# Gated-linear-attention stage: PSUM bank of the filler matmuls issued between the state products

A Trainium2 kernel in raw Bass, reviewed for correctness before it was run.

## The reference

~~~python
import jax, jax.numpy as jnp
from jax import lax
import numpy as np
D_MODEL = 1024
BATCH = 1
SEQ = 1024
DEPTH = 1
DEC_BATCH = 8
DEC_SEQ = 4
PAST_LEN = 1024
PAGE_SIZE = 128
NSA_HEADS = 8
NSA_GROUPS = 2
NSA_HPG = NSA_HEADS // NSA_GROUPS
HEAD_DIM = 64
CMP_STRIDE = 16
CMP_LEN = 2 * CMP_STRIDE
CMP_HID = HEAD_DIM
SLC_BLOCK = 64
N_SEL = 16
WINDOW = 512
Q_BLOCK = 128
GLA_HEADS = 4
GLA_DK = 64
GLA_DV = 128
GLA_GATE_RANK = 16
GLA_TAU = 16.0
GLA_CHUNK = 64
D_FF = -(-8 * D_MODEL // (3 * 256)) * 256
EPS = 1e-6
NSA_Q = NSA_HEADS * HEAD_DIM
NSA_KV = 2 * NSA_GROUPS * HEAD_DIM
NSA_GATE = 3 * NSA_HEADS
GLA_QK = GLA_HEADS * GLA_DK
GLA_V = GLA_HEADS * GLA_DV
SPLIT_SIZES = (NSA_Q, NSA_KV, NSA_KV, NSA_KV, NSA_GATE, GLA_QK, GLA_QK, GLA_V, GLA_GATE_RANK, GLA_V, 2 * D_MODEL)
SPLIT_POINTS = tuple(int(s) for s in np.cumsum(SPLIT_SIZES)[:-1])
D_IN = sum(SPLIT_SIZES)
kernel_name = 'hybrid_nsa_gla_adaln_decoder_step'
def rmsnorm(x, g):
    xf = x.astype(jnp.float32)
    y = xf * lax.rsqrt(jnp.mean(xf * xf, axis=-1, keepdims=True) + EPS)
    return (y * g.astype(jnp.float32)).astype(x.dtype)
def masked_softmax(s, valid):
    s = jnp.where(valid, s.astype(jnp.float32), -jnp.inf)
    m = jnp.max(s, axis=-1, keepdims=True)
    m = jnp.where(jnp.isfinite(m), m, 0.0)
    e = jnp.exp(s - m)
    d = jnp.sum(e, axis=-1, keepdims=True)
    return e / jnp.where(d > 0, d, 1.0)
def compress(kv, w1, b1, w2, pe):
    B, L = kv.shape[:2]
    n_chunk = L // CMP_STRIDE
    ch = kv[:, :n_chunk * CMP_STRIDE].reshape(B, n_chunk, CMP_STRIDE, NSA_GROUPS, HEAD_DIM)
    w1r = w1.reshape(CMP_LEN, HEAD_DIM, CMP_HID)
    first = jnp.einsum('bnpgd,pdh->bngh', ch + pe[:CMP_STRIDE, None, :], w1r[:CMP_STRIDE])
    second = jnp.einsum('bnpgd,pdh->bngh', ch + pe[CMP_STRIDE:, None, :], w1r[CMP_STRIDE:])
    hid = jax.nn.gelu(first[:, :-1] + second[:, 1:] + b1)
    return jnp.einsum('bngh,hd->bngd', hid, w2)
def overlap_matrix(n_cmp, n_slc):
    n = jnp.arange(n_cmp)[:, None] * CMP_STRIDE
    j = jnp.arange(n_slc)[None, :] * SLC_BLOCK
    return ((n < j + SLC_BLOCK) & (n + CMP_LEN > j)).astype(jnp.float32)
def nsa_core(q, qpos, ck, cv, gather_slc, n_slc, wk, wv, wpos):
    B, T = q.shape[:2]
    n_cmp = ck.shape[1]
    s = jnp.einsum('btghd,bngd->btghn', q, ck)
    cvalid = (jnp.arange(n_cmp) * CMP_STRIDE + CMP_LEN)[None, :] <= qpos[:, None] + 1
    p = masked_softmax(s, cvalid[None, :, None, None, :])
    o_cmp = jnp.einsum('btghn,bngd->btghd', p.astype(cv.dtype), cv)
    imp = jnp.einsum('btgn,nj->btgj', p.sum(axis=3), overlap_matrix(n_cmp, n_slc))
    j = jnp.arange(n_slc)[None, :]
    cur = (qpos // SLC_BLOCK)[:, None]
    forced = ((j == 0) | (j == cur) | (j == cur - 1))[None, :, None, :]
    causal = (j <= cur)[None, :, None, :]
    score = jnp.where(forced, jnp.inf, jnp.where(causal, imp, -jnp.inf))
    _, idx = lax.top_k(score, min(N_SEL, n_slc))
    sk, sv = gather_slc(idx)
    kpos = idx[..., None] * SLC_BLOCK + jnp.arange(SLC_BLOCK)
    svalid = (kpos <= qpos[None, :, None, None, None]).reshape(B, T, NSA_GROUPS, 1, -1)
    s = jnp.einsum('btghd,btgkrd->btghkr', q, sk).reshape(B, T, NSA_GROUPS, NSA_HPG, -1)
    p = masked_softmax(s, svalid)
    o_slc = jnp.einsum('btghm,btgmd->btghd', p.astype(sv.dtype), sv.reshape(B, T, NSA_GROUPS, -1, HEAD_DIM))
    s = jnp.einsum('btghd,bsgd->btghs', q, wk)
    dist = qpos[:, None] - wpos[None, :]
    wvalid = (dist >= 0) & (dist < WINDOW) & (wpos >= 0)[None, :]
    p = masked_softmax(s, wvalid[None, :, None, None, :])
    o_win = jnp.einsum('btghs,bsgd->btghd', p.astype(wv.dtype), wv)
    return o_cmp, o_slc, o_win
def nsa_prompt(q, kv_c, kv_s, kv_w, cmpk, cmpv):
    B, L = q.shape[:2]
    ck = compress(kv_c[:, :, 0], *cmpk)
    cv = compress(kv_c[:, :, 1], *cmpv)
    n_slc = L // SLC_BLOCK
    blocks = kv_s.reshape(B, n_slc, SLC_BLOCK, 2, NSA_GROUPS, HEAD_DIM)
    bi = jnp.arange(B)[:, None, None, None]
    gi = jnp.arange(NSA_GROUPS)[None, None, :, None]
    def gather(idx):
        blk = blocks[bi, idx, :, :, gi, :]
        return blk[..., 0, :], blk[..., 1, :]
    win = jnp.pad(kv_w, ((0, 0), (WINDOW, 0), (0, 0), (0, 0), (0, 0)))
    def one_block(i):
        t0 = i * Q_BLOCK
        qb = lax.dynamic_slice_in_dim(q, t0, Q_BLOCK, axis=1)
        wb = lax.dynamic_slice_in_dim(win, t0, WINDOW + Q_BLOCK, axis=1)
        qpos = t0 + jnp.arange(Q_BLOCK)
        wpos = t0 - WINDOW + jnp.arange(WINDOW + Q_BLOCK)
        return nsa_core(qb, qpos, ck, cv, gather, n_slc, wb[:, :, 0], wb[:, :, 1], wpos)
    outs = lax.map(one_block, jnp.arange(L // Q_BLOCK))
    return tuple(o.swapaxes(0, 1).reshape(q.shape) for o in outs)
def nsa_sample(q, kv_c, kv_s, kv_w, cache_c, cache_s, win_buf, page_table, cmpk, cmpv):
    Bd, S = q.shape[:2]
    P = page_table.shape[1] * PAGE_SIZE
    past_c = cache_c[page_table].reshape(Bd, P, 2, NSA_GROUPS, HEAD_DIM)
    full_c = jnp.concatenate([past_c, kv_c], axis=1)
    ck = compress(full_c[:, :, 0], *cmpk)
    cv = compress(full_c[:, :, 1], *cmpv)
    n_slc = -(-(P + S) // SLC_BLOCK)
    nb_past = P // SLC_BLOCK
    nb_new = n_slc - nb_past
    new_blocks = jnp.pad(kv_s, ((0, 0), (0, nb_new * SLC_BLOCK - S), (0, 0), (0, 0), (0, 0)))
    new_blocks = new_blocks.reshape(Bd, nb_new, SLC_BLOCK, 2, NSA_GROUPS, HEAD_DIM)
    bi = jnp.arange(Bd)[:, None, None, None]
    gi = jnp.arange(NSA_GROUPS)[None, None, :, None]
    r = jnp.arange(SLC_BLOCK)
    def gather(idx):
        start = jnp.minimum(idx, nb_past - 1) * SLC_BLOCK
        phys = page_table[bi, start // PAGE_SIZE]
        past = cache_s[phys[..., None], (start % PAGE_SIZE)[..., None] + r, :, gi[..., None], :]
        new = new_blocks[bi, jnp.clip(idx - nb_past, 0, nb_new - 1), :, :, gi, :]
        blk = jnp.where((idx < nb_past)[..., None, None, None], past, new)
        return blk[..., 0, :], blk[..., 1, :]
    w_buf = win_buf.shape[1]
    wkv = jnp.concatenate([win_buf, kv_w], axis=1)
    wpos = P - w_buf + jnp.arange(w_buf + S)
    qpos = P + jnp.arange(S)
    outs = nsa_core(q, qpos, ck, cv, gather, n_slc, wkv[:, :, 0], wkv[:, :, 1], wpos)
    return outs, wkv[:, S:]
def gla_chunk(s0, q, k, v, lg):
    C = q.shape[1]
    b = jnp.cumsum(lg, axis=1)
    o_inter = jnp.einsum('bthk,bhkv->bthv', q * jnp.exp(b), s0)
    tri = (jnp.arange(C)[:, None] >= jnp.arange(C)[None, :])[None, :, :, None, None]
    dec = jnp.exp(jnp.where(tri, b[:, :, None] - b[:, None, :], -jnp.inf))
    a = jnp.einsum('bthk,btshk,bshk->btsh', q, dec, k)
    o_intra = jnp.einsum('btsh,bshv->bthv', a, v)
    b_last = b[:, -1]
    s_new = jnp.exp(b_last)[..., None] * s0 + jnp.einsum('bshk,bshv->bhkv', k * jnp.exp(b_last[:, None] - b), v)
    return s_new, o_inter + o_intra
def gla_scan(s0, q, k, v, lg):
    B, L = q.shape[:2]
    C = GLA_CHUNK if L % GLA_CHUNK == 0 else L
    n = L // C
    def chunks(a):
        return jnp.moveaxis(a.astype(jnp.float32).reshape((B, n, C) + a.shape[2:]), 1, 0)
    def step(s, inp):
        return gla_chunk(s, *inp)
    s_fin, o = lax.scan(step, s0, (chunks(q), chunks(k), chunks(v), chunks(lg)))
    return s_fin, jnp.moveaxis(o, 0, 1).reshape(B, L, GLA_HEADS, GLA_DV)
def block_forward(x, c, core, w_ada, b_ada, g_pre_mix, g_post_mix, w_in, w_gla_a2, b_gla_a, gla_norm_g,
                  w_nsa_o, w_gla_o, w_out, g_pre_ffn, g_post_ffn, w_ff_gate, w_ff_up, w_ff_down):
    B, L, _ = x.shape
    mod = (c @ w_ada + b_ada)[:, None, :]
    sh1, sc1, ga1, sh2, sc2, ga2 = jnp.split(mod, 6, axis=-1)
    h = rmsnorm(x, g_pre_mix) * (1 + sc1) + sh1
    z = h @ w_in
    q_n, kv_c, kv_s, kv_w, g_n, q_g, k_g, v_g, a_g, r_g, m_g = jnp.split(z, SPLIT_POINTS, axis=-1)
    q_n = (q_n * HEAD_DIM ** -0.5).reshape(B, L, NSA_GROUPS, NSA_HPG, HEAD_DIM)
    kv_c = kv_c.reshape(B, L, 2, NSA_GROUPS, HEAD_DIM)
    kv_s = kv_s.reshape(B, L, 2, NSA_GROUPS, HEAD_DIM)
    kv_w = kv_w.reshape(B, L, 2, NSA_GROUPS, HEAD_DIM)
    q_g = (q_g * GLA_DK ** -0.5).reshape(B, L, GLA_HEADS, GLA_DK)
    k_g = k_g.reshape(B, L, GLA_HEADS, GLA_DK)
    v_g = v_g.reshape(B, L, GLA_HEADS, GLA_DV)
    lg = (jax.nn.log_sigmoid((a_g @ w_gla_a2 + b_gla_a).astype(jnp.float32)) / GLA_TAU).reshape(B, L, GLA_HEADS, GLA_DK)
    o_cmp, o_slc, o_win, o_gla, states = core(q_n, kv_c, kv_s, kv_w, q_g, k_g, v_g, lg)
    gates = jax.nn.sigmoid(g_n).reshape(B, L, 3, NSA_GROUPS, NSA_HPG, 1)
    o_nsa = gates[:, :, 0] * o_cmp + gates[:, :, 1] * o_slc + gates[:, :, 2] * o_win
    y_a = o_nsa.reshape(B, L, NSA_Q) @ w_nsa_o
    o_gla = rmsnorm(o_gla.astype(x.dtype), gla_norm_g) * jax.nn.silu(r_g.reshape(B, L, GLA_HEADS, GLA_DV))
    y_b = o_gla.reshape(B, L, GLA_V) @ w_gla_o
    m_a, m_b = jnp.split(jax.nn.sigmoid(m_g), 2, axis=-1)
    mix = (m_a * y_a + m_b * y_b) @ w_out
    x = x + ga1 * rmsnorm(mix, g_post_mix)
    h = rmsnorm(x, g_pre_ffn) * (1 + sc2) + sh2
    f = (jax.nn.silu(h @ w_ff_gate) * (h @ w_ff_up)) @ w_ff_down
    x = x + ga2 * rmsnorm(f, g_post_ffn)
    return x, states
def setup_inputs(seed: int = 0) -> dict:
    key = jax.random.key(seed)
    keys = list(jax.random.split(key, 48))
    def nrm(shape, scale):
        return jax.random.normal(keys.pop(), shape, jnp.float32) * scale
    def gain(shape):
        return 1.0 + nrm(shape, 0.02)
    D = D_MODEL
    n_pages = PAST_LEN // PAGE_SIZE
    n_used = DEC_BATCH * n_pages
    n_pool = n_used + max(1, n_used // 4)
    page_table = jax.random.permutation(keys.pop(), n_pool)[:n_used].reshape(DEC_BATCH, n_pages).astype(jnp.int32)
    w_buf = min(WINDOW, PAST_LEN)
    cmp_in = CMP_LEN * HEAD_DIM
    return {
        'x_prompt': nrm((BATCH, SEQ, D), 1.0),
        'x_sample': nrm((DEC_BATCH, DEC_SEQ, D), 1.0),
        'cache_cmp_kv': nrm((DEPTH, n_pool, PAGE_SIZE, 2, NSA_GROUPS, HEAD_DIM), 1.0),
        'cache_slc_kv': nrm((DEPTH, n_pool, PAGE_SIZE, 2, NSA_GROUPS, HEAD_DIM), 1.0),
        'state_win_kv': nrm((DEPTH, DEC_BATCH, w_buf, 2, NSA_GROUPS, HEAD_DIM), 1.0),
        'state_gla': nrm((DEPTH, DEC_BATCH, GLA_HEADS, GLA_DK, GLA_DV), 0.5),
        'page_table': page_table,
        'c_prompt': nrm((BATCH, D), 1.0),
        'c_sample': nrm((DEC_BATCH, D), 1.0),
        'w_ada': nrm((DEPTH, D, 6 * D), 0.3 * D ** -0.5),
        'b_ada': nrm((DEPTH, 6 * D), 0.02),
        'g_pre_mix': gain((DEPTH, D)),
        'g_post_mix': gain((DEPTH, D)),
        'w_in': nrm((DEPTH, D, D_IN), D ** -0.5),
        'cmp_w1_k': nrm((DEPTH, cmp_in, CMP_HID), cmp_in ** -0.5),
        'cmp_b1_k': nrm((DEPTH, CMP_HID), 0.02),
        'cmp_w2_k': nrm((DEPTH, CMP_HID, HEAD_DIM), CMP_HID ** -0.5),
        'cmp_pe_k': nrm((DEPTH, CMP_LEN, HEAD_DIM), 0.1),
        'cmp_w1_v': nrm((DEPTH, cmp_in, CMP_HID), cmp_in ** -0.5),
        'cmp_b1_v': nrm((DEPTH, CMP_HID), 0.02),
        'cmp_w2_v': nrm((DEPTH, CMP_HID, HEAD_DIM), CMP_HID ** -0.5),
        'cmp_pe_v': nrm((DEPTH, CMP_LEN, HEAD_DIM), 0.1),
        'w_gla_a2': nrm((DEPTH, GLA_GATE_RANK, GLA_QK), GLA_GATE_RANK ** -0.5),
        'b_gla_a': nrm((DEPTH, GLA_QK), 0.02),
        'gla_norm_g': gain((DEPTH, GLA_DV)),
        'w_nsa_o': nrm((DEPTH, NSA_Q, D), NSA_Q ** -0.5),
        'w_gla_o': nrm((DEPTH, GLA_V, D), GLA_V ** -0.5),
        'w_out': nrm((DEPTH, D, D), D ** -0.5),
        'g_pre_ffn': gain((DEPTH, D)),
        'g_post_ffn': gain((DEPTH, D)),
        'w_ff_gate': nrm((DEPTH, D, D_FF), D ** -0.5),
        'w_ff_up': nrm((DEPTH, D, D_FF), D ** -0.5),
        'w_ff_down': nrm((DEPTH, D_FF, D), D_FF ** -0.5),
    }
def reference(x_prompt, x_sample, cache_cmp_kv, cache_slc_kv, state_win_kv, state_gla, page_table,
              c_prompt, c_sample, w_ada, b_ada, g_pre_mix, g_post_mix, w_in,
              cmp_w1_k, cmp_b1_k, cmp_w2_k, cmp_pe_k, cmp_w1_v, cmp_b1_v, cmp_w2_v, cmp_pe_v,
              w_gla_a2, b_gla_a, gla_norm_g, w_nsa_o, w_gla_o, w_out, g_pre_ffn, g_post_ffn,
              w_ff_gate, w_ff_up, w_ff_down):
    collected = [[] for _ in range(8)]
    yp, ys = x_prompt, x_sample
    for l in range(DEPTH):
        cmpk = (cmp_w1_k[l], cmp_b1_k[l], cmp_w2_k[l], cmp_pe_k[l])
        cmpv = (cmp_w1_v[l], cmp_b1_v[l], cmp_w2_v[l], cmp_pe_v[l])
        def prompt_core(q_n, kv_c, kv_s, kv_w, q_g, k_g, v_g, lg, cmpk=cmpk, cmpv=cmpv):
            o_cmp, o_slc, o_win = nsa_prompt(q_n, kv_c, kv_s, kv_w, cmpk, cmpv)
            s0 = jnp.zeros((q_g.shape[0], GLA_HEADS, GLA_DK, GLA_DV), jnp.float32)
            s_fin, o_gla = gla_scan(s0, q_g, k_g, v_g, lg)
            L = kv_w.shape[1]
            keep = min(WINDOW, L)
            return o_cmp, o_slc, o_win, o_gla, (kv_c, kv_s, kv_w[:, L - keep:], s_fin.astype(state_gla.dtype))
        def sample_core(q_n, kv_c, kv_s, kv_w, q_g, k_g, v_g, lg, l=l, cmpk=cmpk, cmpv=cmpv):
            (o_cmp, o_slc, o_win), win_new = nsa_sample(q_n, kv_c, kv_s, kv_w, cache_cmp_kv[l], cache_slc_kv[l],
                                                        state_win_kv[l], page_table, cmpk, cmpv)
            s_fin, o_gla = gla_scan(state_gla[l].astype(jnp.float32), q_g, k_g, v_g, lg)
            return o_cmp, o_slc, o_win, o_gla, (kv_c, kv_s, win_new, s_fin.astype(state_gla.dtype))
        lw = (w_ada[l], b_ada[l], g_pre_mix[l], g_post_mix[l], w_in[l], w_gla_a2[l], b_gla_a[l], gla_norm_g[l],
              w_nsa_o[l], w_gla_o[l], w_out[l], g_pre_ffn[l], g_post_ffn[l], w_ff_gate[l], w_ff_up[l], w_ff_down[l])
        yp, st_p = block_forward(yp, c_prompt, prompt_core, *lw)
        ys, st_s = block_forward(ys, c_sample, sample_core, *lw)
        for i in range(4):
            collected[2 * i].append(st_p[i])
            collected[2 * i + 1].append(st_s[i])
    cmp_p, cmp_s, slc_p, slc_s, win_p, win_s, gla_p, gla_s = [jnp.stack(c) for c in collected]
    return (yp, ys, cmp_p, cmp_s, slc_p, slc_s, win_p, win_s, gla_p, gla_s)
_drawn_inputs = setup_inputs
def setup_inputs(seed=0):
    import zlib
    import numpy as np
    out = dict(_drawn_inputs(seed))
    spreads = {}
    factors = {'cache_slc_kv': 3.959,
     'g_post_mix': 8.0,
     'cmp_w1_k': 2.68,
     'cmp_b1_k': 24.746,
     'cmp_pe_k': 8.0,
     'cmp_b1_v': 37.751,
     'cmp_pe_v': 4.621,
     'b_gla_a': 5.35,
     'gla_norm_g': 8.0,
     'g_pre_ffn': 20.138,
     'g_post_ffn': 34.065}
    for name, (base, spread) in spreads.items():
        noise = np.random.default_rng([zlib.crc32(name.encode()), seed]).standard_normal(out[name].shape)
        drawn = base * np.exp(spread * noise) if base else spread * noise
        out[name] = __import__('jax').numpy.asarray(drawn.astype(out[name].dtype))
    for name, factor in factors.items():
        out[name] = (out[name] * factor).astype(out[name].dtype)
    return out
~~~

## The kernel before

This version failed with a data race:

~~~text
PsumBankConflict: PSUM bank conflict (core 0): DVE READ(ps) and the earlier PE WRITE(ps) both use PSUM bank 3, partitions 0-31, and nothing orders them: the earlier instruction is PE instruction #1295 and engine DVE is only synchronized with PE instructions through #1292. Two engines may not access one 2048-byte PSUM bank within the same 32-partition quadrant at the same time, reads included and whether or not their bytes overlap (here partitions 0-127 on PE and 0-31 on DVE): the bank is one single-ported RAM per partition and the hardware does not arbitrate. On trn2 the NEFF runs to completion and NRT reports TRAINIUM_NC_ERROR_TYPE_PSUM_COLLISION (NRT_EXEC_COMPLETED_WITH_ERR, code 1004), a colliding read can return corrupted data and a colliding Activation or DVE write is mostly dropped; measured for every pairing of a PE write, an Activation read or write and a DVE read or write in one block, clean across quadrants and across banks. Order the two with a semaphore wait, or put them on different banks. (neuron-cc's scheduler fences such pairs, in a pass concourse does not run; Tile serializes the accesses to each PSUM bank.)
Prior Instruction I-3545 :  PE Matmult out=[dt.float32@ps_set+1536:[[4096, 128], [1, 128]]] in=[dt.float32@ident_set:[[128, 128], [1, 128]], dt.float32@ident_set:[[128, 128], [1, 128]]] start_tensor_calc=True stop_tensor_calc=True tile_size=(128, 128) tile_position=(0, 0) 
[cut]
~~~

Parts that the change does not touch are left out, as marked.

~~~python
from contextlib import ExitStack
import numpy as np
import concourse.bacc as bacc
import concourse.bass as bass
from concourse import mybir
from concourse.bass_utils import run_bass_kernel_spmd
F32 = mybir.dt.float32
I32 = mybir.dt.int32
ALU = mybir.AluOpType
ACT = mybir.ActivationFunctionType
X = mybir.AxisListType.X
P = 128
D = 1024
KD = D // P
SEQ = 1024
QT = SEQ // P
NB = 8
DS = 4
ST = NB * DS
T = SEQ + ST
TT = QT + 1
NW = T // 3
NN = 3
PAST = 1024
PAGE = 128
NPAGE = PAST // PAGE
WIN = 512
HD = 64
HP = 4
GD = 2 * HD
GDK = 64
GDV = 128
GH = 4
RANK = 16
CH = 64
DFF = 2816
KF = DFF // P
NCOND = 1 + NB
EPS = 1e-6
NEG = -1e30
CL = 32
CS = 16
NCMP = PAST // CS - 1
SLC = 64
NSLC = PAST // SLC
SLOTS = 6
C_Q = 0
C_KVC = 512
C_KVS = C_KVC + 256
C_KVW = C_KVS + 256
C_GN = C_KVW + 256
C_QG = C_GN + 24
C_KG = C_QG + 256
C_VG = C_KG + 256
C_AG = C_VG + 512
C_RG = C_AG + RANK
C_MG = C_RG + 512
Z_Q, Z_KC, Z_KS, Z_KW, Z_QG, Z_KG, Z_VC, Z_VS, Z_VW, Z_VG, ZU = 0, 4, 5, 6, 7, 9, 11, 12, 13, 14, 18
Z_TAIL = Z_VS
SH1, SC1, GA1, SH2, SC2, GA2 = (8 * i for i in range(6))
V_BADA, V_GPRE, V_GPOST, V_GPRE2, V_GPOST2, V_GNORM, V_B1K, V_B1V, V_N = 0, 48, 56, 64, 72, 80, 81, 82, 83
HALF = T // 2
NH = HALF // 2
FORE = KF - KD
# ... lines 65 to 76 left out
def allocate(nc, ctx):
    m = Box()
    m.nc = nc
    def sb(name, shape, dt=F32):
        return ctx.enter_context(nc.sbuf_tensor(name, shape, dt))
    def sem(name):
        return nc.alloc_semaphore(name)
    m.sb, m.sem = sb, sem
    m.ps = ctx.enter_context(nc.psum_tensor("ps", [P, 8, 512], F32))
    m.ring = sb("ring", [P, SLOTS, KD, P])
    m.hT = sb("hT", [P, KD, T])
    WORK = 4352
# ... lines 89 to 102 left out
    m.x2_kept = nc.dram_tensor("x2_kept", (P, KD, T), F32, kind="Internal").ap()
# ... lines 104 to 106 left out
    m.peT = sb("peT", [P, 64])
    m.ident = sb("ident", [P, P])
    m.acc = sb("acc", [P, T])
    m.agT = m.acc[0:32, :]
# ... lines 111 to 161 left out
EARLY = 16
MIDDLE = 24
FIRST_LATE = EARLY + MIDDLE
LATER = 48 - FIRST_LATE
# ... lines 166 to 215 left out
def stage_prepare(m, I, O):
# ... lines 217 to 242 left out
    NP = NB // 2
# ... lines 244 to 247 left out
    ROUNDS = [(it, kv) for it in range(NP) for kv in range(2)]
# ... lines 249 to 257 left out
    with nc.Block() as block:
# ... lines 259 to 280 left out
        def _(pool):
            pool.memset(m.narrow[:, :, 56:64], 0.0)
            pool.memset(m.narrow[:, :, RANK:32], 0.0).then_inc(id0, 1)
            pool.wait_ge(id0, 1)
            pool.memset(m.ident[:, :], 0.0).then_inc(id0, 1)
            pool.wait_ge(id0, 2)
            pool.affine_select(out=m.ident[:, :], in_=m.ident[:, :], compare_op=ALU.not_equal, fill=1.0, base=0,
                               pattern=[[-1, P]], channel_multiplier=1).then_inc(id0, 1)
            pool.wait_ge(id0, 3)
# ... lines 290 to 306 left out
        def _(pe):
            pe.wait_ge(id0, 3)
            pe.wait_ge(vec_in, 16 * 14)
            pe.transpose(ps[:, 6, 0:V_N], rows[0:V_N, :], m.ident[0:V_N, 0:V_N])
            pe.transpose(ps[:, 6, 128:192], pes, m.ident[0:64, 0:64])
            pe.wait_ge(c_in, 32)
            for k in range(KD):
                ins = pe.transpose(ps[:, 6, 256 + 16 * k:256 + 16 * k + NCOND], cr[:, k * P:(k + 1) * P],
                                   m.ident[0:NCOND, 0:NCOND])
            ins.then_inc(rows_T, 1)
            pe.wait_ge(rows_out, 3)
            def turn(r):
# ... lines 319 to 321 left out
                for b in range(2):
                    if kv == 0:
                        pe.wait_ge(pages_in[it][b], 128)
                    for j in range(NPAGE):
                        ins = pe.transpose(ps[:, 2 * b + j // 4, (j % 4) * P:(j % 4 + 1) * P],
                                           pages[it % 2][b][:, j, kv * GD:(kv + 1) * GD], m.ident[:, :])
                    ins.then_inc(turned[b], 1)
                if r:
# ... lines 330 to 364 left out
            for g, (j, half) in enumerate(groups):
# ... lines 366 to 369 left out
                for i in range(4):
                    ins = pe.transpose(ps[:, g % 4, i * P:(i + 1) * P], xs[:, 4 * half + i, j * P:(j + 1) * P],
                                       m.ident[:, :])
                ins.then_inc(xT_done, 1)
            pe.wait_ge(xn_done[0], 5)
            for j in range(KD):
                ins = pe.transpose(ps[:, 4, j * ST:(j + 1) * ST], xs[0:ST, QT, j * P:(j + 1) * P],
                                   m.ident[0:ST, 0:ST])
            ins.then_inc(xT_done, 1)
        @block.scalar
# ... lines 380 to 444 left out
        def _(dve):
# ... lines 446 to 453 left out
            dve.tensor_copy(m.peT[:, :], ps[:, 6, 128:192]).then_inc(rows_out, 1)
            dve.tensor_reduce(m.fold[:, :], m.ident[:, :].rearrange("p (j c) -> p c j", j=4)[:, 0:NCOND, :], X, ALU.add)
            dve.tensor_copy(m.cT[:, :, 0:NCOND],
                            ps[:, 6, 256:384].rearrange("p (k c) -> p k c", c=16)[:, :, 0:NCOND]).then_inc(rows_out, 1)
# ... lines 458 to 521 left out
def stage_project(m, I, O):
    nc, ps = m.nc, m.ps
    NS = 4
# ... lines 525 to 540 left out
    QU = 4
    PAIRS = ZU // 2
# ... lines 543 to 555 left out
    PRODUCTS = ("P1", "P2", "P6", "P5", "P7", "P3", "P4")
# ... lines 557 to 560 left out
    JOINS = ("c11", "u2", "u4", "u3", "c22", "c12", "c21")
    READ_LAST = {"P2": "c11", "P6": "u2", "P5": "c22", "P7": "u3", "P3": "c12", "P4": "c21"}
# ... lines 563 to 586 left out
    with nc.Block() as block:
# ... lines 588 to 643 left out
        def _(pe):
# ... lines 645 to 718 left out
            for i in range(TT):
# ... lines 720 to 725 left out
                for c, t in enumerate((Z_KC, Z_KS, Z_KW, Z_VC)):
                    ins = pe.transpose(ps[0:n, b, c * P:(c + 1) * P], m.zT[:, t, tok], m.ident[:, :])
                ins.then_inc(tposed, 1)
                for c, t in enumerate((Z_VS, Z_VW)):
                    ins = pe.transpose(ps[0:n, b + 1, c * P:(c + 1) * P], m.zT[:, t, tok], m.ident[:, :])
                if i < QT:
                    ins = pe.transpose(ps[0:n, b + 1, 256:280], sgT[:, tok], m.ident[0:24, 0:24])
                ins.then_inc(tposed, 1)
                for h in range(GH):
                    ins = pe.transpose(ps[0:n, b + 2, h * P:(h + 1) * P], m.zT[:, Z_VG + h, tok], m.ident[:, :])
                ins.then_inc(tposed, 1)
        @block.scalar
# ... lines 738 to 812 left out
                dve.wait_ge(tposed, 3 * i + 2)
                if i < QT:
                    dve.tensor_copy(m.gates[:, i, :], ps[:, b + 1, 256:280])
                dve.tensor_copy(m.vtm[0:n, i], ps[0:n, b + 1, 0:256].rearrange("p (c n) -> p c n", c=2)).then_inc(
                    rows_dve, 1)
                dve.wait_ge(tposed, 3 * i + 3)
                dve.tensor_copy(m.vg[0:n, i], ps[0:n, b + 2, :].rearrange("p (c n) -> p c n", c=4)).then_inc(
                    rows_dve, 1)
    m.loads = [l0[s] + (6, 6, 5, 5, 0, 0)[s] for s in range(SLOTS)]
def keep(pool, done, ap, pattern, base, mult):
    ins = pool.affine_select(out=ap, in_=ap, compare_op=ALU.is_ge, fill=0.0, base=base, pattern=pattern,
                             channel_multiplier=mult)
    return ins
def recurrence_masks(pool, m, cst):
    M12, mS, bm = m.mask_pair, m.mask_new, m.batch_mask
    m1 = M12[:, 0, :]
    m2 = M12[:, 1, :].rearrange("p (c h t) -> p c h t", c=2, h=2)
    n = 0
    for ins in (pool.memset(M12, 0.0), pool.memset(mS, 1.0), pool.memset(bm, 1.0)):
        ins.then_inc(cst, 1)
        n += 1
    pool.wait_ge(cst, n)
    pool.memset(m1, 1.0).then_inc(cst, 1)
    pool.memset(m2[:, :, 1, :], 1.0).then_inc(cst, 1)
    n += 2
    pool.wait_ge(cst, n)
    first = [(m1.rearrange("p (c t) -> p c t", c=4), [[32, 4], [1, 32]], 0, -1),
             (m2[:, :, 1, :], [[-64, 2], [0, 32]], 0, 1),
             (mS.rearrange("p (c t) -> p c t", c=8), [[4, 8], [1, 4]], 0, -1),
             (bm, [[-4, 8]], 0, 1)]
    second = [(m1.rearrange("p (c t) -> p c t", c=4), [[-32, 4], [0, 32]], 0, 1),
              (m2[:, :, 1, :], [[64, 2], [0, 32]], 31, -1),
              (mS.rearrange("p (c t) -> p c t", c=8), [[-4, 8], [0, 4]], 0, 1),
              (bm, [[4, 8]], 3, -1)]
    for group in (first, second):
        for ap, pattern, base, mult in group:
            keep(pool, cst, ap, pattern, base, mult).then_inc(cst, 1)
            n += 1
        pool.wait_ge(cst, n)
def stage_gla(m, I, O):
    nc, ps = m.nc, m.ps
    tail = m.zT[:, Z_TAIL:ZU, :].rearrange("p a b -> p (a b)")
    ogf = m.oglaT[:, :, :].rearrange("p a b -> p (a b)")
    W = m.work
    S = tail[:, 0:17 * GDV].rearrange("p (c v) -> p c v", v=GDV)
    S0 = [tail[:, 2176 + 1024 * p:3200 + 1024 * p].rearrange("p (b v) -> p b v", v=GDV) for p in range(2)]
    kl = tail[:, 4288:4288 + 2048].rearrange("p (i c k) -> p i c k", i=QT, c=2)
    B = m.B
    Qd, Kd = ogf[:, 2 * T:3 * T], ogf[:, 3 * T:4 * T]
    Qo, Ko = W[:, 0:T], W[:, T:2 * T]
    KL = m.acc[:, :]
    am = W[:, 2112:2112 + 1024].rearrange("p (b x) -> p b x", b=2)
    square = W[:, 3136:3264]
    M12, mS, bm = m.mask_pair, m.mask_new, m.batch_mask
    eiB = W[:, 3848:3848 + 288]
    amS = W[0:ST, 4136:4200]
    decay = [W[:, 4200:4224], W[:, 4308:4332]]
    ss, rstd = W[:, 4224:4260], W[:, 4272:4308]
    NP = QT * GH
    sqS = W[0:ST, 0:512]
    klB = [B[p][0:ST, 0:1024].rearrange("p (b k) -> p b k", b=NB) for p in range(2)]
    s0_in = [m.sem(f"sample_states_in{p}") for p in range(2)]
    st_out, s0_out = m.sem("gla_states_stored"), m.sem("sample_states_stored")
    cst = m.sem("gla_masks_steps")
    far_ready, far_e, far_done = m.sem("exponents_to_chunk_end"), m.sem("factors_to_chunk_end"), m.sem("state_keys_decayed")
    d_ready, e_ready, m_done, own = (m.sem("decay_exponents"), m.sem("decay_factors"), m.sem("operands_decayed"),
                                     m.sem("gla_vector_steps"))
    kl_T, kl_done, kv_mm, s_done = (m.sem("keys_transposed"), m.sem("keys_copied"), m.sem("state_products"),
                                    m.sem("states_advanced"))
    a_mm, a_done, o_mm, o_done = m.sem("gla_scores"), m.sem("gla_scores_masked"), m.sem("gla_sums"), m.sem("gla_kept")
    smp_sc, ams_ok, ei_ok, klb_ok = (m.sem("sample_scores"), m.sem("sample_scores_masked"), m.sem("sample_queries_spread"),
                                     m.sem("sample_keys_spread"))
    smp_add, smp_own, smp_out, smp_kept, s0_done = (m.sem("sample_state_products"), m.sem("sample_scores_applied"),
                                                    m.sem("sample_outputs_summed"), m.sem("sample_outputs_kept"),
                                                    m.sem("sample_states_advanced"))
    sq, nrm, rt, oT, ow = (m.sem("gla_squares"), m.sem("gla_mean_squares"), m.sem("gla_rstd"), m.sem("gla_transposed"),
                           m.sem("gla_written"))
    scaled = m.sem("gla_scaled")
    w1_zero, w1_in = m.sem("first_layer_zeroed"), m.sem("first_layer_in")
    w1k = first_layer_in_ring(m)
    ada_used, ada_row, ada_kept = (m.sem("middle_modulation_used"), m.sem("middle_modulation_rows"),
                                   m.sem("middle_modulation_kept"))
    values_out = m.sem("value_rows_stored")
    MB, NM = 2, MIDDLE // 2
    START, STATES = (2, 1), ((1, 4, 7, 10, 13), (2, 5, 8, 11))
    assert NM == sum(START) + sum(map(len, STATES))
    per = [START[p] + len(STATES[p]) for p in range(2)]
    with nc.Block() as block:
        @block.sync
        def _(sp):
            def units(*pairs):
                for j in pairs:
                    sp.wait_ge(ada_used, j - 1)
                    for c in range(2):
                        slot = 2 * (j % 2) + c
                        load_ada_unit(sp, m, I, EARLY + 2 * j + c, slot, m.mid_in[slot])
            for p in range(2):
                sp.dma_start(S0[p], I["state_gla"][0].rearrange("b (q h) k v -> q (h k) b v", q=2)[p]).then_inc(
                    s0_in[p], 16)
            units(2, 3)
            v = m.vtm[:, 0:QT, 0, :]
            sp.dma_start(O["slc_p"][0, 0].rearrange("(i p) a g d -> p i (a g d)", p=P)[:, :, GD:2 * GD], v).then_inc(
                values_out, 16)
            units(4, 5, 6)
            v = m.vtm[:, QT - WIN // P:QT, 1, :]
            sp.dma_start(O["win_p"][0, 0].rearrange("(i p) a g d -> p i (a g d)", p=P)[:, :, GD:2 * GD], v).then_inc(
                values_out, 16)
            for x, name in enumerate(("slc_s", "win_s")):
                to = O[name][0].rearrange("b t a g d -> b t (a g d)")
                to = to[:, WIN - DS:WIN, GD:2 * GD] if name == "win_s" else to[:, :, GD:2 * GD]
                sp.dma_start(to, m.vtm[0:ST, QT, x, :]).then_inc(values_out, 16)
            units(7, 8)
            for p in range(2):
                sp.wait_ge(s_done, (p + 1) * 32)
                sp.dma_start(O["gla_p"][0, 0].rearrange("(q h) k v -> q (h k) v", q=2)[p], S[:, 16, :]).then_inc(
                    st_out, 16)
                if p:
                    sp.wait_ge(w1_zero, 2)
                    for g in range(2):
                        load_first_layer(sp, I["cmp_w1_k"], w1k, g, w1_in)
                sp.wait_ge(s0_done, 2 * p + 2)
                sp.dma_start(O["gla_s"][0].rearrange("b (q h) k v -> q (h k) b v", q=2)[p], S0[p]).then_inc(s0_out, 16)
                if p == 0:
                    units(9, 10, 11)
            sp.wait_ge(st_out, 32)
            sp.wait_ge(s0_out, 32)
            sp.wait_ge(w1_in, 32)
            sp.wait_ge(values_out, 64)
        @block.gpsimd
        def _(pool):
            pool.memset(Qo[:, 0:SEQ].rearrange("p (c h t) -> p c h t", h=2, t=32)[:, :, 0, :], 0.0).then_inc(cst, 1)
            pool.wait_ge(cst, 1)
            pool.memset(kl[0:64, :, 1, :], 0.0).then_inc(cst, 1)
            pool.memset(kl[64:128, :, 0, :], 0.0).then_inc(cst, 1)
            pool.wait_ge(cst, 3)
            for done, value in zip(m.rows_out, m.rows_stored):
                pool.wait_ge(done, value)
            pool.memset(Ko[:, 0:SEQ].rearrange("p (c h t) -> p c h t", h=2, t=32)[:, :, 1, :], 0.0).then_inc(cst, 1)
            pool.wait_ge(cst, 4)
            pool.memset(eiB, 0.0).then_inc(cst, 1)
            pool.wait_ge(cst, 5)
            pool.memset(ss, 1.0).then_inc(cst, 1)
            pool.wait_ge(ada_used, NM)
            for g in range(2):
                pool.memset(w1k[64 * g:64 * g + 64, :, 64 - 64 * g:128 - 64 * g], 0.0).then_inc(w1_zero, 1)
        @block.tensor
        def _(pe):
            pairs = iter(range(NM))
            def ada(n):
                for _ in range(n):
                    j = next(pairs)
                    if j:
                        pe.wait_ge(ada_row, j)
                        ada_turn(pe, m, MB, m.mid_rows)
                    for c in range(2):
                        pe.wait_ge(m.mid_in[2 * (j % 2) + c], 16 * (j // 2 + 1))
                    ada_product(pe, m, j % 2, MB).then_inc(ada_used, 1)
            def turn_keys(p):
                pe.wait_ge(far_done, p + 1)
                for i in range(QT):
                    pe.transpose(ps[:, i // 4, (i % 4) * P:(i % 4 + 1) * P], KL[:, i * P:(i + 1) * P], m.ident[:, :])
                pe.transpose(ps[0:ST, 3, 2 * P:3 * P], KL[:, SEQ:T], m.ident[:, :]).then_inc(kl_T, 1)
            ada(START[0])
            turn_keys(0)
            for p in range(2):
                q = m.zT[:, Z_QG + p, :]
                if p:
                    ada(START[1])
                    pe.wait_ge(smp_kept, 1)
                    pe.wait_ge(s0_done, 2)
                pe.wait_ge(kl_done, 4 * p + 4)
                for j in range(2 * QT):
                    if j >= 4:
                        pe.wait_ge(s_done, 32 * p + 2 * (j - 4) + 2)
                    pe.matmul(ps[:, 4 + j % 4, 0:256], kl[:, j // 2, j % 2, :],
                              m.vg[:, j // 2, 2 * p:2 * p + 2, :].rearrange("p h v -> p (h v)"),
                              start=True, stop=True).then_inc(kv_mm, 1)
                    if j in STATES[p]:
                        ada(1)
                    else:
                        pe.matmul(ps[:, 3, 0:P], m.ident[:, :], m.ident[:, :], start=True, stop=True)
                pe.wait_ge(ada_row, sum(per[:p + 1]))
                if p:
                    ada_turn(pe, m, MB, m.mid_rows).then_inc(ada_used, 1)
                    pe.wait_ge(ada_kept, NM)
                pe.wait_ge(s_done, 32 * p + 32)
                def scores(i):
                    tok = slice(i * P, (i + 1) * P)
                    for c, (a, b) in enumerate(((Kd, Qd), (Ko, Qo))):
                        for hh in range(2):
                            r = slice(64 * hh, 64 * hh + 64)
                            ins = pe.matmul(ps[:, 2 * (i % 2) + hh, c * P:(c + 1) * P], a[r, tok], b[r, tok], start=True,
                                            stop=True)
                    ins.then_inc(a_mm, 1)
                def sums(i):
                    for hh in range(2):
                        for a in range(2):
                            pe.matmul(ps[:, 4 + 2 * (i % 2) + hh, 0:P], am[:, i % 2, (2 * hh + a) * P:(2 * hh + a + 1) * P],
                                      m.vg[:, i, 2 * p + hh, :], start=a == 0, stop=False)
                    for c in range(2):
                        for hh in range(2):
                            r = slice(64 * hh, 64 * hh + 64)
                            bank = 4 + 2 * (i % 2) + hh
                            ins = pe.matmul(ps[64 * c:64 * c + 64, bank, 0:P],
                                            q[r, i * P + 64 * c:i * P + 64 * c + 64], S[r, 2 * i + c, :], start=False, stop=True)
                    ins.then_inc(o_mm, 1)
                pe.wait_ge(m_done, 5 * p + 5)
                for hh in range(2):
                    r = slice(64 * hh, 64 * hh + 64)
                    ins = pe.matmul(ps[0:ST, 6 + hh, 0:ST], Kd[r, SEQ:T], Qd[r, SEQ:T], start=True, stop=True)
                ins.then_inc(smp_sc, 1)
                scores(0)
                pe.wait_ge(klb_ok, p + 1)
                for i in range(QT):
                    if i + 1 < QT:
                        if i >= 1:
                            pe.wait_ge(a_done, QT * p + i)
                        scores(i + 1)
                    pe.wait_ge(a_done, QT * p + i + 1)
                    if i == 1:
                        pe.wait_ge(ams_ok, p + 1)
                    if i >= 2:
                        pe.wait_ge(o_done, QT * p + i - 1)
                    sums(i)
                if p == 0:
                    turn_keys(1)
                pe.wait_ge(o_done, QT * p + QT - 1)
                for b in range(NB):
                    for hh in range(2):
                        ins = pe.matmul(ps[64 * hh:64 * hh + 64, 4 + b // 4, (b % 4) * P:(b % 4 + 1) * P],
                                        klB[p][:, b, 64 * hh:64 * hh + 64], m.vg[0:ST, QT, 2 * p + hh, :],
                                        start=True, stop=True)
                ins.then_inc(smp_add, 1)
                pe.wait_ge(o_done, QT * p + QT)
                pe.wait_ge(ei_ok, p + 1)
                pe.wait_ge(s0_in[p], 16)
                for hh in range(2):
                    ins = pe.matmul(ps[0:ST, 6 + hh, 0:P], amS[:, hh * ST:(hh + 1) * ST], m.vg[0:ST, QT, 2 * p + hh, :],
                                    start=True, stop=False)
                ins.then_inc(smp_own, 1)
                pe.wait_ge(smp_own, p + 1)
                for b in range(NB):
                    for hh in range(2):
                        r = slice(64 * hh, 64 * hh + 64)
                        out = ps[0:ST, 6 + hh, 0:P]
                        ins = pe.matmul(out, eiB[r, b * ST:(b + 1) * ST], S0[p][r, b, :], start=False, stop=b == NB - 1)
                ins.then_inc(smp_out, 1)
            for i in range(TT):
                n = P if i < QT else ST
                pe.wait_ge(scaled, i + 1)
                if i >= 4:
                    pe.wait_ge(ow, i - 3)
                for h in range(GH):
                    ins = pe.transpose(ps[:, i % 4, h * P:h * P + n], m.vg[0:n, i, h, :], m.ident[0:n, 0:n])
                ins.then_inc(oT, 1)
        @block.scalar
        def _(act):
            pairs = iter(range(NM))
            half = lambda a, h: a[:, 0:SEQ].rearrange("p (c h t) -> p c h t", h=2, t=32)[:, :, h, :]
            def ada(n):
                for _ in range(n):
                    j = next(pairs)
                    act.wait_ge(ada_used, j + 1)
                    if j:
                        ada_keep(act, m, EARLY + 2 * j - 2, MB).then_inc(ada_kept, 1)
                    ada_rows(act, m, MB, m.mid_rows).then_inc(ada_row, 1)
            def far(p):
                act.wait_ge(far_ready, p + 1)
                act.activation(KL, KL, ACT.Exp).then_inc(far_e, 1)
                act.activation(decay[p][:, 0:16], B[p][:, 0:SEQ].rearrange("p (c t) -> p c t", t=CH)[:, :, CH - 1],
                               ACT.Exp).then_inc(e_ready, 1)
                act.activation(decay[p][:, 16:24], B[p][:, SEQ:T].rearrange("p (c t) -> p c t", t=DS)[:, :, DS - 1],
                               ACT.Exp).then_inc(e_ready, 1)
            far(0)
            for p in range(2):
                if p == 0:
                    ada(1)
                act.wait_ge(d_ready, 3 * p + 1)
                act.activation(Kd, Qd, ACT.Exp, scale=-1.0).then_inc(e_ready, 1)
                act.wait_ge(e_ready, 7 * p + 3)
                act.activation(Qd, Qd, ACT.Exp).then_inc(e_ready, 1)
                if p:
                    act.wait_ge(kl_T, p + 1)
                    for c in range(2):
                        for g in range(2):
                            r = slice(64 * c, 64 * c + 64)
                            act.activation(kl[r, 4 * g:4 * g + 4, c, :], ps[r, g, :].rearrange("p (i k) -> p i k", i=4),
                                           ACT.Copy).then_inc(kl_done, 1)
                act.wait_ge(d_ready, 3 * p + 2)
                act.activation(half(Qo, 1), half(Qo, 1), ACT.Exp).then_inc(e_ready, 1)
                act.wait_ge(d_ready, 3 * p + 3)
                act.activation(half(Ko, 0), half(Ko, 0), ACT.Exp, scale=-1.0).then_inc(e_ready, 1)
                if p == 0:
                    ada(1)
                    act.wait_ge(kl_T, p + 1)
                    act.wait_ge(cst, 3)
                    for c in range(2):
                        for g in range(2):
                            r = slice(64 * c, 64 * c + 64)
                            act.activation(kl[r, 4 * g:4 * g + 4, c, :], ps[r, g, :].rearrange("p (i k) -> p i k", i=4),
                                           ACT.Copy).then_inc(kl_done, 1)
                act.activation(B[p], B[p], ACT.Exp).then_inc(e_ready, 1)
                ada(per[p] - (START[0] if p == 0 else 0))
                if p:
                    act.wait_ge(ada_used, NM + 1)
                    ada_keep(act, m, EARLY + 2 * NM - 2, MB).then_inc(ada_kept, 1)
                for i in range(QT):
                    act.wait_ge(o_done, QT * p + i + 1)
                    for hh in range(2):
                        act.activation(square, m.vg[:, i, 2 * p + hh, :], ACT.Square,
                                       accum_out=ss[:, GH * i + 2 * p + hh:GH * i + 2 * p + hh + 1]).then_inc(sq, 1)
                    if p == 0 and i == 4:
                        far(1)
            act.wait_ge(nrm, 2)
            act.activation(rstd[:, 0:NP], ss[:, 0:NP], ACT.Sqrt).then_inc(rt, 1)
            act.wait_ge(nrm, 5)
            act.activation(rstd[:, NP:NP + GH], ss[:, NP:NP + GH], ACT.Sqrt).then_inc(rt, 1)
            for i in range(TT):
                n = P if i < QT else ST
                act.wait_ge(oT, i + 1)
                act.activation(m.oglaT[:, :, i * P:i * P + n], ps[:, i % 4, :].rearrange("p (h t) -> p h t", h=GH)[:, :, 0:n],
                               ACT.Copy, scale=m.vecT[:, V_GNORM:V_GNORM + 1]).then_inc(ow, 1)
        @block.vector
        def _(dve):
            steps = [0]
            def chain(ins):
                steps[0] += 1
                ins.then_inc(own, 1)
                dve.wait_ge(own, steps[0])
            def blocks(a, n, lo=0, hi=SEQ):
                return a[:, lo:hi].rearrange("p (c t) -> p c t", t=n)
            def at(a, n, t, lo=0, hi=SEQ):
                v = blocks(a, n, lo, hi)
                return v[:, :, t:t + 1].to_broadcast([P, v.shape[1], n])
            half = lambda a, h: a[:, 0:SEQ].rearrange("p (c h t) -> p c h t", h=2, t=32)[:, :, h, :]
            def far(p):
                b = B[p]
                dve.tensor_tensor(blocks(KL, CH), at(b, CH, CH - 1), blocks(b, CH), ALU.subtract)
                chain(dve.tensor_tensor(blocks(KL, DS, SEQ, T), at(b, DS, DS - 1, SEQ, T), blocks(b, DS, SEQ, T),
                                        ALU.subtract))
                dve.sem_inc(far_ready, 1)
            def state_keys(p):
                dve.wait_ge(far_e, p + 1)
                dve.tensor_tensor(KL, KL, m.zT[:, Z_KG + p, :], ALU.mult).then_inc(far_done, 1)
            def near(p):
                b = B[p]
                dve.tensor_tensor(blocks(Qd, 32), blocks(b, 32), at(b, 32, 15), ALU.subtract)
                chain(dve.tensor_tensor(blocks(Qd, DS, SEQ, T), blocks(b, DS, SEQ, T), at(b, DS, 0, SEQ, T),
                                        ALU.subtract))
            def bound(p):
                dve.tensor_scalar(Qd, Qd, -40.0, 40.0, ALU.max, ALU.min).then_inc(d_ready, 1)
            def middle(p):
                b = B[p]
                if p == 0:
                    dve.wait_ge(cst, 4)
                mid = at(b, CH, 31)[:, :, 0:32]
                dve.tensor_tensor(half(Qo, 1), half(b, 1), mid, ALU.subtract).then_inc(d_ready, 1)
                dve.tensor_tensor(half(Ko, 0), half(b, 0), mid, ALU.subtract).then_inc(d_ready, 1)
            def operand(p, x):
                q, k = m.zT[:, Z_QG + p, :], m.zT[:, Z_KG + p, :]
                dve.wait_ge(e_ready, 7 * p + (4, 4, 5, 6, 7)[x])
# ... lines 1174 to 1351 left out
def stage_samples(m, I, O):
    nc, ps = m.nc, m.ps
    W, tail = m.work, m.tail
    RB = 2 * HP * DS
    BQ = P // RB
    NQ = NB // BQ
# ... lines 1358 to 1362 left out
    KT = [tail[:, 1024 * i:1024 + 1024 * i] for i in range(2)]
    S = tail[:, 2048:3104]
    PT = tail[:, 3104:4256].rearrange("p (j r) -> p j r", r=P)
# ... lines 1366 to 1382 left out
    NJ = NSLC - 2
# ... lines 1384 to 1395 left out
    KJ = [0, NPAGE, WIN // P]
# ... lines 1397 to 1401 left out
    ADA = [[1, 0, 0], [0, 1, 0], [0, 0, 0]]
    NA = LATER // 2
# ... lines 1404 to 1406 left out
    with nc.Block() as block:
# ... lines 1408 to 1447 left out
        def _(pe):
# ... lines 1449 to 1469 left out
            def turn_keys(q, br, b):
# ... lines 1471 to 1475 left out
                for j in range(KJ[br]):
                    ins = pe.transpose(ps[:, 3 + 2 * (n % 2) + j // 4, (j % 4) * P:(j % 4 + 1) * P],
                                       kv[b][:, j, 0:GD] if br == 1 else kw[b % 2][:, j, :], m.ident[:, :])
                ins.then_inc(kT, 1)
            for r, (q, br) in enumerate(seq):
# ... lines 1481 to 1511 left out
                for j in range(max(KJ[br], 1)):
                    ins = pe.transpose(ps[0:w, 5 + j // 4, (j % 4) * P:(j % 4 + 1) * P], S[:, j * P:j * P + w], m.ident[:, :])
                if br:
                    ins = pe.transpose(ps[0:ST, 2, P:2 * P], S[:, KJ[br] * P:KJ[br] * P + ST], m.ident[:, :])
                ins.then_inc(pT, 1)
                ada(ADA[br][1])
# ... lines 1518 to 1535 left out
                pe.wait_ge(on_ok, r + 1)
                pe.transpose(ps[:, 2, 2 * P:3 * P], on, m.ident[:, :]).then_inc(oT, 1)
            pe.wait_ge(rows_ok, NA)
            ada_turn(pe, m).then_inc(turned_last, 1)
        @block.scalar
        def _(act):
# ... lines 1542 to 1549 left out
            for r, (q, br) in enumerate(seq):
# ... lines 1551 to 1560 left out
                L = 63 if br == 0 else KJ[br] * P + ST
# ... lines 1562 to 1574 left out
        def _(dve):
# ... lines 1576 to 1603 left out
            for r, (q, br) in enumerate(seq):
                L = 63 if br == 0 else KJ[br] * P + ST
# ... lines 1606 to 1674 left out
def stage_attention(m, I, O):
# ... lines 1676 to 1678 left out
    PT = [vgf[:, 1024 * i:1024 * (i + 1)].rearrange("p (g n) -> p g n", g=2) for i in range(2)]
# ... lines 1680 to 1694 left out
    N = len(turned)
# ... lines 1696 to 1765 left out
    with nc.Block() as block:
# ... lines 1767 to 1799 left out
        def _(pe):
# ... lines 1801 to 1824 left out
            def turn(p):
                y, kt = pieces[p]
                n = 4 if kt is None else len(kt)
                for g, (bank, sem) in enumerate(((4, t4), (5, t5))):
# ... lines 1829 to 1840 left out
                    for j in range(n):
                        ins = pe.transpose(ps[:, bank, j * P:(j + 1) * P], src[:, j * P:(j + 1) * P], m.ident[:, :])
                    ins.then_inc(sem, 1)
            def value(p):
# ... lines 1845 to 1862 left out
            def factors(k):
                pe.wait_ge(fac_ok, 2 * k + 2)
                pe.wait_ge(c4, at4["factors", k])
                for i in range(4):
                    ins = pe.transpose(ps[:, 4, i * P:(i + 1) * P], facw[k % 2][:, i * P:(i + 1) * P], m.ident[:, :])
                ins.then_inc(t4, 1)
            pe.wait_ge(cv_ok, 2)
# ... lines 1870 to 2026 left out
def stage_merge(m, I, O):
# ... lines 2028 to 2048 left out
    R_JOIN = ("c11", "u2", "u4", "g11", "u3", "c22", "c12", "g22", "c21", "g12", "g21")
    M_JOIN = ("c11", "u2", "u4", "u3", "c22", "c12", "c21", "ya0", "ya1", "yb0", "yb1")
    NJ, NC, NP = 11, 5, 11
# ... lines 2052 to 2274 left out
def stage_mix(m, I, O):
    nc, ps = m.nc, m.ps
    u0, l0 = m.used, m.loads
    R = m.rest
# ... lines 2279 to 2292 left out
    LAG = 5
    EARLY_ROOT = 12
    groups = [(h, k) for h in range(2) for k in range(KD)]
    G = len(groups)
    with nc.Block() as block:
# ... lines 2298 to 2332 left out
        def _(pe):
# ... lines 2334 to 2352 left out
            for i in range(G + LAG):
                if i < G:
# ... lines 2355 to 2357 left out
                    for j in range(4):
                        ins = pe.transpose(ps[:, 4 + i % 4, j * P:(j + 1) * P], xr[:, 4 * h + j, k * P:(k + 1) * P],
                                           m.ident[:, :])
                    ins.then_inc(xT, 1)
                if i == G - 1:
                    for k in range(KD):
                        ins = pe.transpose(ps[:, 3, k * ST:(k + 1) * ST], xs[:, k * P:(k + 1) * P], m.ident[0:ST, 0:ST])
                    ins.then_inc(xT, 1)
                if i >= LAG:
# ... lines 2367 to 2468 left out
def stage_ffn_up(m, I, O):
# ... lines 2470 to 2485 left out
    SLOT = (0, 1, 2, 3, 0, 1, 2), (3, 0, 1, 2, 3, 0, 1)
# ... lines 2487 to 2622 left out
DOWN_ROWS = (0, FORE, KD)
DOWN_K = (4, 4, 3)
DOWN_SLOTS = (4, 0)
STEPS = [(s, u, c) for s in range(2) for u in range(KD // 2) for c in range(3)]
# ... lines 2627 to 2650 left out
def stage_ffn_down(m, I, O):
# ... lines 2652 to 2662 left out
    N_STEP, N_SUM = len(STEPS), 2 * KD // 2
    PA = N_STEP // 2
# ... lines 2665 to 2682 left out
    G = len(groups)
# ... lines 2684 to 2689 left out
    with nc.Block() as block:
# ... lines 2691 to 2723 left out
        def _(pe):
# ... lines 2725 to 2760 left out
            for i in range(TT):
# ... lines 2762 to 2765 left out
                for k in range(KD):
                    ins = pe.transpose(ps[0:n, 2 * (i % 4) + k // 4, (k % 4) * P:(k % 4 + 1) * P],
                                       m.hT[:, k, i * P:i * P + n], m.ident[:, :])
                ins.then_inc(yT, 1)
        @block.scalar
# ... lines 2771 to 2884 left out
OUTS = [("y_p", (1, SEQ, D)), ("y_s", (NB, DS, D)),
# ... lines 2886 to 2889 left out
STAGES = [stage_prepare, stage_project, stage_gla, stage_compress, stage_samples, stage_attention, stage_merge,
# ... lines 2891 to 2900 left out
def kernel(**inputs):
    nc = bacc.Bacc("TRN2", target_bir_lowering=False, num_devices=1)
    arrays, I, O = {}, {}, {}
    for name, a in inputs.items():
        a = np.ascontiguousarray(a)
        arrays["in_" + name] = a
        I[name] = nc.dram_tensor("in_" + name, a.shape, mybir.dt.from_np(a.dtype), kind="ExternalInput").ap()
    for name, shape in OUTS:
        O[name] = nc.dram_tensor("out_" + name, shape, F32, kind="ExternalOutput").ap()
# ... lines 2910 to 2913 left out
~~~

## The change

While the recurrent states of the gated linear attention advance, TensorE issues one key-value product per 64-token chunk and then waits for VectorE. In the steps that carry no modulation product, an identity-by-identity matmul fills the gap, so the array stays busy and its clock does not drop. The result is never read. The change places this filler in PSUM bank 0, whose turned keys have already been copied out when the loop starts.

~~~diff
--- before.py
+++ after.py
@@ -989,9 +989,9 @@
                               start=True, stop=True).then_inc(kv_mm, 1)
                     if j in STATES[p]:
                         ada(1)
                     else:
-                        pe.matmul(ps[:, 3, 0:P], m.ident[:, :], m.ident[:, :], start=True, stop=True)
+                        pe.matmul(ps[:, 0, 0:P], m.ident[:, :], m.ident[:, :], start=True, stop=True)
                 pe.wait_ge(ada_row, sum(per[:p + 1]))
                 if p:
                     ada_turn(pe, m, MB, m.mid_rows).then_inc(ada_used, 1)
                     pe.wait_ge(ada_kept, NM)
~~~

## The check

The check is the build for the chip, then a run in the instruction-level simulator with its race detector on. The run must end, and the outputs must be finite and agree with the reference within bounds. The ways it can end:

A. it passes
B. a data race: two accesses to the same memory (SBUF, PSUM or DRAM) that nothing orders, a PSUM bank conflict among them
C. a semaphore race: a wait that different increments can meet, or an increment or clear that is not ordered with a wait and can change what the wait sees
D. deadlock or hang: instructions wait on each other for ever, whether the build finds the cycle, the simulator stops, or the run times out
E. NaN or inf turns up in an output or on the way
F. wrong values: finite, but they differ from the reference by more than the check allows
G. a read of memory that was never written or still holds another tile's data, or an access out of bounds
H. the build refuses the kernel: no space, an operand or instruction that the hardware rules do not allow, or a check of the builder such as low-precision accumulation
I. the chip stops the program with an error

## The review, before the run

The only change is the output of the filler, now `pe.matmul(ps[:, 0, 0:P], m.ident[:, :], m.ident[:, :], start=True, stop=True)`. It has no semaphore, so increments and waits are unchanged. The question is who else touches bank 0, on all four quadrants, while the fillers can be in flight.

**Old conflict.** `turn_keys` puts the sample keys at `ps[0:ST, 3, 2 * P:3 * P]`. DVE has to read them to build `klB`, and PE waits on `klb_ok` only after the state loop. That fits the reported DVE read on partitions 0-31. The PE numbers also fit: the product and filler of j = 8 and those of j = 9 would be #1292 to #1295. Bank 0 holds none of those sample keys.

**Bank 0 before the loop.** `turn_keys` writes `ps[:, i // 4, ...]`, which is banks 0 and 1 for `QT = 8`. ACT reads them in four copies, each with `.then_inc(kl_done, 1)`. PE stops at `pe.wait_ge(kl_done, 4 * p + 4)` before j = 0. The values are 4 and 8, and ACT gives exactly four per trip, so all four copies are finished in both trips. This closes the riskiest pair, the ACT read of bank 0 against the filler.

**Previous scores, p = 1.** `scores(i)` uses banks `2 * (i % 2) + hh`, so even i uses bank 0. Trip 0 waits for `a_done` up to 8 before its last `sums`, so the masking reads are finished. `turn_keys(1)` and the fillers of trip 1 come later on PE.

**Scores after the fillers.** The readers of `scores(0)` wait on `a_mm`, which rises on a later PE matmul than every filler. Matmuls finish in program order, so that increment also covers the filler after j = 15, which has no increment of its own.

**Other users during the loop.** State products go to banks 4 to 7. Modulation products, their turn and their reads are given `MB = 2`. That helper is not shown, but `ada(START[1])` is issued while ACT may be copying banks 0 and 1 and bank 3 holds the sample keys. The existing code is therefore only sound if the helper stays in bank 2. The sample sums of trip 0 are in banks 4 to 7.

**Row tiles.** The filler uses all 128 rows, and `scores(0)` then writes bank 0 from rows 0-63. These tiles share array rows, so they cannot run side by side. `sums` already follows full-row matmuls with 64-row ones in one bank without a wait. The separate `smp_own` wait covers truly disjoint rows, 0-31 against 64-127.

**Accumulation bits.** The Trainium skill's page on PSUM says that a starting matmul clears the written bits of its whole bank over the quadrants it writes. No group is open in bank 0: the scores use `start=True, stop=True`, and the rest are transposes. The open groups of `sums` are in banks 4 to 7 and come after the loop.

**Data and shape.** The output is 128 fp32 columns, 512 bytes of one 2 KiB bank. `m.ident` was built in the first stage and is only read afterwards. The filler values are finite, and later writes replace the columns before any read. Nothing waits on a filler, so no deadlock is added.

**Trips.** There are 16 - 5 = 11 fillers in trip 0 and 16 - 4 = 12 in trip 1, all behind the same `kl_done` wait.

**Least trust.** The hidden DVE body of this stage deserves the least trust. A DVE read of bank 0 between `kl_T` and `a_mm` would recreate the fault. However, the only contents of bank 0 then are the turned keys, and ACT copies all 128 partitions of them. A second fault later in the program, hidden by the earlier stop, is the remaining risk.

Chances: A 89%, B 6%, C 1%, D 1%, E 0.5%, F 1.5%, G 0.5%, H 0.3%, I 0.2%.

Forecast: A

## The result

The version failed with a data race.

~~~text
RaceCondition: Single-core race (core 0)
WRITE(big) without proper synchronization with prior op WRITE(big) which is Pool instruction #88, but this WRITE is only synchronized with Pool instructions through #87.
Prior Instruction I-3444 :  PL Memset wait:S[gla_masks_steps]>=5 out=[dt.float32@big_set+34368:[[34496, 128], [1, 36]]] mode=Const constant=1065353216  update:S[gla_masks_steps]++1
Current Instruction I-4125 : ACT Activation wait:S[gla_kept]>=1 out=[dt.float32@big_set+33280:[[34496, 128], [1, 128]], dt.float32@big_set+34368:[[34496, 128], [1, 1]]] in=[dt.float32@big_set+23232:[[34496, 128], [1, 128]], 0, 1, 0] func=ActivationFunctionType.Square  update:S[gla_squares]++1
~~~

## The repair

A later version passed the same check. Against the failing version:

~~~diff
--- before.py
+++ after.py
@@ -1110,21 +1110,26 @@
                         for g in range(2):
                             r = slice(64 * c, 64 * c + 64)
                             act.activation(kl[r, 4 * g:4 * g + 4, c, :], ps[r, g, :].rearrange("p (i k) -> p i k", i=4),
                                            ACT.Copy).then_inc(kl_done, 1)
                 act.activation(B[p], B[p], ACT.Exp).then_inc(e_ready, 1)
                 ada(per[p] - (START[0] if p == 0 else 0))
                 if p:
                     act.wait_ge(ada_used, NM + 1)
                     ada_keep(act, m, EARLY + 2 * NM - 2, MB).then_inc(ada_kept, 1)
+                if p == 0:
+                    act.wait_ge(cst, 6)
                 for i in range(QT):
                     act.wait_ge(o_done, QT * p + i + 1)
                     for hh in range(2):
+                        n = 2 * (QT * p + i) + hh
+                        if n:
+                            act.wait_ge(sq, n)
                         act.activation(square, m.vg[:, i, 2 * p + hh, :], ACT.Square,
                                        accum_out=ss[:, GH * i + 2 * p + hh:GH * i + 2 * p + hh + 1]).then_inc(sq, 1)
                     if p == 0 and i == 4:
                         far(1)
             act.wait_ge(nrm, 2)
             act.activation(rstd[:, 0:NP], ss[:, 0:NP], ACT.Sqrt).then_inc(rt, 1)
             act.wait_ge(nrm, 5)
             act.activation(rstd[:, NP:NP + GH], ss[:, NP:NP + GH], ACT.Sqrt).then_inc(rt, 1)
             for i in range(TT):
~~~

## Which parts matter

Each of these was run through the same check:

- only the part of the repair at lines 1119 to 1119 (from `for i in range(QT):`) of the failing version: failed with a data race, as before
- only the part of the repair at lines 1122 to 1122 (from `act.activation(square, m.vg[:, i, 2 * p + hh, :], ACT.Square,`) of the failing version: failed with a data race, as before

## Why

**The fault.** The race is in unchanged code of `stage_gla`, between GpSimd and ScalarE over `ss`. GpSimd fills it with `pool.memset(ss, 1.0).then_inc(cst, 1)`. Counting increments of `cst` in that block: one for `Qo`, two for `kl`, one for `Ko`, one for `eiB`, and the sixth for `ss`. ScalarE later writes columns of `ss` through `accum_out=ss[:, GH * i + 2 * p + hh:...]`. The only wait on `cst` in the ScalarE block is `act.wait_ge(cst, 3)`, which covers the `kl` memsets and nothing after them.

**The message matches.**
- The prior write is a memset of 1065353216, which is 1.0 in fp32, over 36 columns at `big_set+34368`. It waits for `gla_masks_steps` to reach 5. That is the memset of `ss`.
- The current write is a Square with outputs at offsets 33280 and 34368. In elements both minus their place in `W` (3136 and 4224) give 30144, so they are `square` and column 0 of `ss`.
- Column 0 and `wait:S[gla_kept]>=1` give p = 0, i = 0, hh = 0, the first Square.

Before that Square, ScalarE waits on `o_done`, which brings in order from other engines. The message says the write is synchronized with Pool instructions through #87, one short of the memset. A wait for `eiB` somewhere on that path would explain #87, but the line is not shown.

**Why it appeared now.** The earlier version stopped at a filler's bank conflict in the state loop, before any Square was checked. Moving the filler to bank 0 let the run go on. The repair leaves the filler in bank 0 and passes, so the move itself is sound.

**The repair.** It has two parts, and the part runs show that each alone still fails with a data race.
- `act.wait_ge(cst, 6)` before the loop puts the memset ahead of every Square. It is needed only for p = 0, because ScalarE takes its waits in program order. This cures the reported race by real ordering.
- `act.wait_ge(sq, n)` with `n = 2 * (QT * p + i) + hh` makes each Square wait for all earlier ones; n runs from 1 to 31, and the first Square has no predecessor. Every Square writes the same scratch, `square`, and the ScalarE block of the failing version has no wait on `sq`. `o_done` comes from left-out VectorE lines and is waited for once per pair of Squares, so it cannot order the second Square of a pair after the first. In the shown lines nothing reads `square`, so this orders writes whose order changes no visible value.

**What is not settled.** The message of either part run is not printed. That the first part alone stops on `square`, and the second alone on `ss`, is what the code suggests but was not seen. The VectorE lines that lead to `o_done` are left out.

## On a chip

The memset of `ss` is a real unordered write: if GpSimd were held back long enough, 1.0 would replace a sum of squares and the root-mean-square scale of those rows would be wrong. The code makes this unlikely, since the memset comes directly after that of `eiB` while the first Square must wait for the state loop of the first trip and its first scores and sums; no chip run is shown. The repeated writes of `square` would do no harm in the lines shown, because only `accum_out` is used.

## The review in hindsight

The review's account of bank 0 held: the repaired version passes with the filler there. The step that went wrong is in the opening, "The question is who else touches bank 0". It took the unchanged rest of the program as already proven. The earlier run had stopped at a DVE read that conflicted with PE instruction #1295, a filler in the state loop, so what depends on later steps had not been checked. The review did name the risk, "A second fault later in the program, hidden by the earlier stop", but gave a data race 6% and did not look for such a fault in the shown lines.

Much of it could be read in lines that were shown. Following `ss` gives a GpSimd writer that makes the sixth increment of `cst` and a ScalarE writer whose block waits for `cst` only up to 3. Following `square` gives one scratch written 32 times by ScalarE with no wait on `sq` between. The left-out VectorE lines could have carried the order for `ss`, so that place could only be marked open. No left-out VectorE line was needed to see that no wait at all stands between the two Squares of one `i`.

## What to carry to other kernels

When a version only removes the first fault that a checker stopped at, treat everything after that stop as unreviewed, and trace its buffers as if it were new code. For each buffer that one engine initialises and another fills, count the initialiser's increment and find a wait that reaches that value; here 6 was needed and the ScalarE block waited for 3. Check scratch outputs that one engine writes again and again as well: in the run above, ordering the initialisation alone still left a data race.
